# A change to a kernel

A Trainium2 kernel in Tile. Each change is traced through the code before it is run; then its result is given, and at the end why.

## The inputs

From the reference program:

~~~python
D_MODEL = 1024
BATCH = 1
SEQ = 256
DEPTH = 2
D_CONV_A = 512
CONV_A_WIDTH = 3
D_CONV_B = 512
CONV_B_WIDTH = 31
N_HEADS = 16
HEAD_DIM = 64
D_ATTN = N_HEADS * HEAD_DIM
BLOCK_Q = 128
N_GROUPS = 4
EXPERTS_PER_GROUP = 8
N_EXPERTS = N_GROUPS * EXPERTS_PER_GROUP
TOP_K = 2
D_EXPERT = 512
ROW_CHUNK = 256
LN_EPS = 1e-5
DEEPNORM_ALPHA = (2 * DEPTH) ** 0.25
DEEPNORM_BETA = (8 * DEPTH) ** -0.25
N_EVEN = (DEPTH + 1) // 2
N_ODD = DEPTH // 2
D_IN_EVEN = 3 * D_CONV_A + 2 * D_CONV_B
D_MIX_EVEN = D_CONV_A + D_CONV_B
N_HEADS_2 = D_MODEL // HEAD_DIM
MOBA_HEADS = N_HEADS_2 // 2
DIL_HEADS = N_HEADS_2 - MOBA_HEADS
MOBA_BLOCK = 256
MOBA_TOPK = 3
MOBA_QCHUNK = 16
DIL_PAIRS = ((128, 1), (512, 4), (2048, 16))
DIL_BLOCK = 128
NSA_HEADS = N_HEADS_2
NSA_GROUPS = 4
NSA_HPG = NSA_HEADS // NSA_GROUPS
NSA_CMP_LEN = 32
NSA_CMP_STRIDE = 16
NSA_CMP_HIDDEN = 2 * HEAD_DIM
NSA_SEL_BLOCK = 64
NSA_SEL_TOPN = 16
NSA_WINDOW = 512
NSA_WIN_BLOCK = 128
NSA_QCHUNK = 32
def setup_inputs(seed=0):
    out = dict(first_inputs(seed))
    for name, value in second_inputs(seed + 1).items():
        if name != "x":
            out[name + "_2"] = value
    return out
def setup_inputs(seed=0):
    import zlib
    import numpy as np
    out = dict(_drawn_inputs(seed))
    spreads = {}
    factors = {'even_conv_b_bias': 4.733,
     'even_norm_b_b': 8.0,
     'router_group_b': 8.0,
     'router_expert_b': 7.54,
     'norm_mix_2': 8.0,
     'norm_ffn_2': 5.122,
     'norm_ple_2': 200.0,
     'qn_moba_2': 8.0,
     'kn_moba_2': 8.0,
     'qn_dil_2': 8.0,
     'kn_dil_2': 8.0,
     'qn_nsa_2': 8.0,
     'kn_cmp_2': 88.179,
     'kn_slc_2': 8.0,
     'kn_win_2': 8.0,
     'cmp_k_pos_2': 8.0,
     'cmp_k_b1_2': 64.0,
     'cmp_k_b2_2': 170.788,
     'cmp_v_pos_2': 23.47,
     'cmp_v_b1_2': 200.0,
     'cmp_v_b2_2': 64.0}
    for name, (base, spread) in spreads.items():
        noise = np.random.default_rng([zlib.crc32(name.encode()), seed]).standard_normal(out[name].shape)
        drawn = base * np.exp(spread * noise) if base else spread * noise
        out[name] = jnp.asarray(drawn.astype(out[name].dtype))
    for name, factor in factors.items():
        out[name] = (out[name] * factor).astype(out[name].dtype)
    return out
~~~

## The kernel

This version passes the check below. Parts that the changes do not touch are left out, as marked.

~~~python
import heapq
from collections import deque
from contextlib import ExitStack
import numpy as np
import concourse.bass as bass
import concourse.tile as tile
from concourse import mybir
from concourse._compat import with_exitstack
F32 = mybir.dt.float32
F32R = mybir.dt.float32r
BF = mybir.dt.bfloat16
I32 = mybir.dt.int32
AF = mybir.ActivationFunctionType
OP = mybir.AluOpType
AX = mybir.AxisListType
PSUM = bass.MemoryType.PSUM
DRAM = bass.MemoryType.DRAM
SEQ = 256
# ... lines 19 to 52 left out
def tile_kernel(ctx: ExitStack, tc: tile.TileContext, A, out, first=0, last=9):
    nc = tc.nc
    V, S, G, T, Q = nc.vector, nc.scalar, nc.gpsimd, nc.tensor, nc.sync
    NA, NB, NC, ND = 7, 6, 4, 3
    const = ctx.enter_context(tc.tile_pool(name="const", bufs=1))
    sm = ctx.enter_context(tc.tile_pool(name="sm", bufs=2))
# ... lines 59 to 63 left out
    def bank():
        return psum.tile([128, 512], F32, name="ps", tag="ps")
# ... lines 66 to 186 left out
    for i, sh, cut in halves:
# ... lines 188 to 264 left out
    def vector_loads(vr):
        lo, hi = (0 if first < 4 else 8), (14 if last > 3 else 8)
# ... lines 267 to 282 left out
        G.affine_select(trib, ones_t, [[1, 128]], OP.is_gt, 0.0, base=0, channel_multiplier=-1)
# ... lines 284 to 288 left out
        G.iota(iot, [[1, 32]], base=1, channel_multiplier=0, allow_small_or_imprecise_dtypes=True)
    jdent = None
    if last > 3:
        qgain = const.tile([128, 8], F32, name="qgain")
# ... lines 293 to 326 left out
        ps = bank()
        for _ in range(n if first < 4 else 0):
            T.matmul(ps, onesb, onesb[:, None, :].to_broadcast([128, 4, 128]), start=True, stop=True)
    def mm3(ps, lh, ll, rh, rl, start, stop, **kw):
        T.matmul(ps, lh, rh, start=start, stop=False, **kw)
        T.matmul(ps, lh, rl, start=False, stop=False, **kw)
        T.matmul(ps, ll, rh, start=False, stop=stop, **kw)
    def feat_unit(xh, xl, opening=False):
        ps = bank()
# ... lines 336 to 349 left out
        ps = bank()[:, 0:256]
# ... lines 351 to 355 left out
        ps = bank()
# ... lines 357 to 371 left out
        V.tensor_scalar(t, src, scale, eps, op0=OP.mult, op1=OP.add)
        r = sm.tile([128, n], F32, name=name + "r")
        G.tensor_tensor(out=r, in0=t, in1=expo[:, :n], op=OP.pow)
# ... lines 375 to 384 left out
    class Rows:
        def __init__(self, c):
            self.c = c
            self.st = sm.tile([128, 2, 6], F32, name="lnst")
            self.src = [x[:, c, n * 512:(n + 1) * 512] for n in range(2)]
        def add(self, n, ps):
# ... lines 391 to 412 left out
        ps = bank()
# ... lines 414 to 444 left out
    def conv_mix():
        mp = rt["pool"]
        with tc.tile_pool(name="cm", bufs=1, reuse_waits="tile") as cp:
# ... lines 448 to 525 left out
            for i in range(2):
                pc = feat_unit(xh, xl)
                sc = cp.tile([128, 2, SEQ], F32, name="sc", tag="sg")
# ... lines 529 to 699 left out
    def moe(layer):
        stage = 2 * layer + 1
        with tc.tile_pool(name="wd", bufs=ND, reuse_waits="tile") as wd, \
                tc.tile_pool(name="mg", bufs=2, reuse_waits="tile") as mg:
# ... lines 704 to 737 left out
            def weigh(g):
# ... lines 739 to 745 left out
                S.activation(dwt.rearrange("p a b -> p (a b)"), ps, AF.Copy)
# ... lines 747 to 768 left out
            def down(e):
# ... lines 770 to 782 left out
                for c in range(4):
                    S.activation(y4s[q][32 * ee:32 * ee + 32, c * 256:(c + 1) * 256], pd[32 * c:32 * c + 32, 0:256],
                                 AF.Copy)
# ... lines 786 to 801 left out
            def row_norm(t, n):
                q = slice(n * 512, (n + 1) * 512)
                for j, op in ((0, OP.mult), (1, OP.add)):
                    ps = bank()
                    T.matmul(ps, ident[0:2, j:j + 1].to_broadcast([2, 128]), t[0:2, q], start=True, stop=True)
                    for c in range(2):
                        V.tensor_tensor(out=x[:, c, q], in0=x[:, c, q], in1=ps, op=op)
            def overflow():
                pos, wt = rt["pos"], rt["wt"]
                rv = nc.values_load(rt["flag"], min_val=0, max_val=SEQ)
                with tc.If(rv > CAP):
# ... lines 813 to 817 left out
                    xt = [hl.tile([128, 4, SEQ], F32, name="xt", tag="h") for _ in range(2)]
# ... lines 819 to 826 left out
                    with tc.For_i(0, NE, 1) as ei:
# ... lines 828 to 830 left out
                        for j in range(4):
# ... lines 832 to 838 left out
                            for n in range(2):
                                Q.dma_start(wdt, wdv[:, j, n * 512:(n + 1) * 512])
                                for c in range(2):
                                    T.matmul(py, hh[:, c * 128:(c + 1) * 128], wdt, start=True, stop=True)
                                    o = x[:, c, n * 512:(n + 1) * 512]
                                    V.scalar_tensor_tensor(o, py, wcol[:, c, :], o, op0=OP.mult, op1=OP.add)
            gathered(0, 0, rt["first"])
            early = None
            if last > 3 and layer == 0:
                early = block2_consts(*[hl.tile([128, D], F32, name="consts", tag="l") for _ in range(2)])
# ... lines 849 to 886 left out
            dst = [x[:, c, :] for c in range(2)] if last == stage or stage == 1 else \
                [hl.tile([128, D], F32, name="xn", tag="h") for _ in range(2)]
# ... lines 889 to 916 left out
    def stick_mix():
        with tc.tile_pool(name="st", bufs=1, reuse_waits="tile") as cp, \
                tc.tile_pool(name="stw", bufs=2, reuse_waits="tile") as cw:
            xh, xl, yh, yl = take_c()
            identb = cp.tile([128, 128], BF, name="identb")
            G.affine_select(identb, ones_t, [[-1, 128]], OP.is_equal, 0.0, base=0, channel_multiplier=1)
            neg = cw.tile([128, 128], F32, name="neg", tag="kt", bufs=1)
            G.memset(neg, -BIG)
            negb = cp.tile([128, 128], BF, name="negb")
            G.affine_select(negb, neg, [[-1, 128]], OP.is_ge, 0.0, base=0, channel_multiplier=1)
            none = cp.tile([128, 1], F32R, name="none")
            G.memset(neg, -1.0)
            G.tensor_copy(none, neg[:, 0:1])
# ... lines 930 to 937 stand in the diff
                vs = [turned(c, kq) for kq in range(2)]
                warm(5 if c == 0 else 8)
                xf = [cw.tile([128, 4, 128], F32, name="xf", tag=t, bufs=3 if c else 1)
                      for t in (("sp", "sp") if c else ("vt", "kt"))]
                for i in range(4):
                    S.activation(xf[0][:, i, :], vs[0][:, i, :], AF.Identity, scale=g(i), bias=b(i))
                    V.tensor_scalar(xf[1][:, i, :], vs[1][:, i, :], g(4 + i), b(4 + i), op0=OP.mult, op1=OP.add)
                for kq in range(2):
                    s = (slice(None), slice(4 * kq, 4 * kq + 4), slice(c * 128, (c + 1) * 128))
                    S.activation(xh[s], xf[kq], AF.Copy)
                    (V if c else G).tensor_tensor(out=xl[s], in0=xf[kq], in1=xh[s].bitcast(F32), op=OP.subtract)
            split_to(here[0] + 3)
            gb = []
            def end_load(name, n):
                gb.append(cp.tile([128, 512], F32, name="gb"))
                Q.dma_start(gb[-1], flat(A[name], n * 512, [[0, 128], [1, 512]]))
            def end_norm(n, op):
                v = x[:, :, n * 512:(n + 1) * 512]
                V.tensor_tensor(out=v, in0=v, in1=gb[-1][:, None, :].to_broadcast([128, 2, 512]), op=op)
            end_load("ln_ffn_g", 0)
            for i, (n, name, op) in enumerate(((0, "ln_ffn_g", OP.mult), (0, "ln_ffn_b", OP.add),
                                               (1, "ln_ffn_g", OP.mult), (1, "ln_ffn_b", OP.add))):
                if i:
                    later(3 * i + 9, lambda name=name, n=n: end_load(name, n))
                later(3 * i + 11, lambda n=n, op=op: end_norm(n, op))
            later(5, rt["prep"])
            def zmm(o, l, r, start=False, stop=False):
                T.matmul(o, l, r, start=start, stop=stop, skip_group_check=True)
            def attn(hg, qt, kt, vt):
                st = {}
                def scores(m):
# ... lines 969 to 977 stand in the diff
                        S.activation(sp[:, a:a + n], z[:, 0:n], AF.Abs)
                    S.activation(sp, sp, AF.Exp, scale=-1.0)
                    S.activation(sp, sp, AF.Ln, bias=ones_t[:, 0:1])
                    for z, a, n in ((z0, 0, 512), (z1, 512, 256)):
                        V.scalar_tensor_tensor(sp[:, a:a + n], z[:, 0:n], 0.0, sp[:, a:a + n], op0=OP.max, op1=OP.add)
                    st[m] = (z0, z1, sp)
                def parts(m):
                    sp = st[m][2]
                    sh = cw.tile([128, 768], F32R, name="sh")
                    S.activation(sh, sp, AF.Copy)
                    sl = cw.tile([128, 768], F32R, name="sl", tag="sp", bufs=3)
                    V.tensor_tensor(out=sl, in0=sp, in1=sh.bitcast(F32), op=OP.subtract)
                    st[m] = st[m][:2] + (sh, sl)
                def sums(m):
                    z0, z1, sh, sl = st[m]
                    z0v = z0.rearrange("p (r t) -> p r t", r=2)
                    for v in (sh, sl):
                        zmm(z0, ntri, v[:, 0:512])
                        zmm(z0v[:, :, 128:256], nones, v[:, 512:768].rearrange("p (r t) -> p r t", r=2),
                            stop=v is not sh)
                        zmm(z1[:, 0:256], ntri, v[:, 512:768], stop=v is not sh)
                    a = cw.tile([128, 768], F32, name="a", tag="sp", bufs=3)
                    S.activation(a[:, 0:512], z0, AF.Exp)
                    S.activation(a[:, 512:768], z1[:, 0:256], AF.Exp)
                    st[m] = a
                def values(m):
                    a = st[m]
                    po = bank()
                    for i in range(2):
                        for r in range(2):
                            f = slice(m * 128 + r * 64, m * 128 + r * 64 + 64)
                            if i == 0:
                                T.matmul(po[64 * r:64 * r + 64, 0:256], vt[:, 0, f], a[:, r * 256:(r + 1) * 256],
                                         start=True, stop=False)
                            else:
                                T.matmul(po[64 * r:64 * r + 64, 128:256], vt[:, 1, f],
                                         a[:, 512 + r * 128:640 + r * 128], start=False, stop=True)
                    k = 2 * hg + m
                    S.activation(yh[:, k, :], po[:, 0:256], AF.Copy)
                    V.tensor_tensor(out=yl[:, k, :], in0=po[:, 0:256], in1=yh[:, k, :].bitcast(F32), op=OP.subtract)
                for n, f in STICK:
                    for m in range(2):
# ... lines 1020 to 1029 stand in the diff
                ps = tok_unit(xh, xl)
                vt = cw.tile([128, 2, 256], F32, name="vt", bufs=1)
                V.tensor_copy(vt.rearrange("p a b -> p (a b)"), ps)
                attn(hg, qt, kt, vt)
            give_c(3)
            mixer_out(yh, yl, 1)
    xt2 = x.rearrange("p c d -> p (c d)").rearrange("p (k t) -> p k t", k=8)
    class Norm:
        def __init__(self, pool, tag, i, late):
            self.pool, self.g = pool, fv(NORM + i)
            self.squares = {2: (0,), 4: (1, 2, 3)} if late else {u + 1: (u,) for u in range(4)}
            self.h = pool.tile([128, 8, SEQ], F32R, name="xh", tag=tag + "h")
            self.l = pool.tile([128, 8, SEQ], F32R, name="xl", tag=tag + "l")
            self.sum = pool.tile([128, SEQ], F32, name="ssum")
        def put(self, u, alone=False):
            if u < 4:
                for k in (2 * u, 2 * u + 1):
                    if alone and u % 2:
                        V.tensor_scalar(self.h[:, k, :], xt2[:, k, :], self.g(k), None, op0=OP.mult)
                    else:
                        S.activation(self.h[:, k, :], xt2[:, k, :], AF.Copy, scale=self.g(k))
# ... lines 1051 to 1056 left out
            for v in self.squares.get(u, ()):
                sq = self.pool.tile([128, 2, SEQ], F32, name="sq", bufs=2)
                S.activation(sq, xt2[:, 2 * v:2 * v + 2, :], AF.Square)
                if v == 0:
                    G.tensor_tensor(out=self.sum, in0=sq[:, 0, :], in1=sq[:, 1, :], op=OP.add)
                elif v == 3:
                    self.sums = [self.sum, sq[:, 0, :], sq[:, 1, :]]
                else:
                    for m in range(2):
                        G.tensor_tensor(out=self.sum, in0=self.sum, in1=sq[:, m, :], op=OP.add)
# ... lines 1067 to 1075 left out
        def spread(self):
            self.rb = self.pool.tile([128, SEQ], F32, name="rb")
            ps = bank()
            for c in range(2):
                rc = self.pool.tile([128, 128], F32, name="rc", bufs=2)
                V.tensor_copy(rc, self.r[:, c:c + 1].to_broadcast([128, 128]))
                T.transpose(ps[:, c * 128:(c + 1) * 128], rc, ident)
            S.activation(self.rb, ps[:, 0:256], AF.Copy)
    def enter(norm):
        g, b = fv(LN_FFN_G + 1), fv(LN_FFN_B + 1)
        rows_ = rt.get("rows")
        if rows_ is None:
            rows_ = [hl.tile([128, D], F32, name="xn", tag="l") for _ in range(2)]
# ... lines 1089 to 1091 left out
        for c in range(2):
            vs = [turned(c, kq, rows_) for kq in range(2)]
            warm(8)
            for j in range(8):
# ... lines 1096 to 1099 left out
                elif k < 4:
                    S.activation(o, v, AF.Identity, scale=g(k), bias=b(k))
                else:
                    V.tensor_scalar(o, v, g(k), b(k), op0=OP.mult, op1=OP.add)
        for u in range(5):
            norm.put(u, True)
    def leave(u, pool):
        ps = bank()
# ... lines 1108 to 1113 left out
        S.activation(o[:, 0, :], v[:, 0, :], AF.Copy)
# ... lines 1115 to 1117 left out
    def add_unit(u, ps, nxt):
        V.tensor_tensor(out=xt2[:, 2 * u:2 * u + 2, :], in0=xt2[:, 2 * u:2 * u + 2, :],
                        in1=ps.rearrange("p (m t) -> p m t", m=2), op=OP.add)
        nxt(u)
    def feat_out(yh, yl, nxt):
        pss = [bank() for _ in range(4)]
        def part(u, h, l, c0, ks):
            for m in range(2):
                q = slice(c0 + m * 128, c0 + m * 128 + 128)
                for i, k in enumerate(ks):
# ... lines 1128 to 1145 left out
    def head_norm(pool, ps, norm, name):
# ... lines 1147 to 1150 left out
        V.tensor_reduce(out=ss, in_=sq.rearrange("p (c h d) -> p c h d", c=2, h=4), axis=AX.X, op=OP.add)
        V.tensor_tensor(out=ss, in0=ss, in1=norm.rq[:, :, None].to_broadcast([128, 2, 4]), op=OP.mult)
        V.tensor_scalar(ss, ss, RMS_EPS, None, op0=OP.add)
        rr = sm.tile([128, 2, 4], F32, name="hrs")
        G.tensor_tensor(out=rr, in0=ss, in1=expo[:, 0:8].rearrange("p (c h) -> p c h", c=2), op=OP.pow)
        o = pool.tile([128, 2, 256], F32, name=name, tag="tk", bufs=2)
        def scale():
            V.tensor_tensor(out=rr, in0=rr, in1=norm.r[:, :, None].to_broadcast([128, 2, 4]), op=OP.mult)
            for c in range(2):
                V.tensor_tensor(out=o[:, c, :].rearrange("p (h d) -> p h d", h=4), in0=v[:, c],
                                in1=rr[:, c, :, None].to_broadcast([128, 4, 64]), op=OP.mult)
        return o, scale
    def turn_heads(o, perm, swap):
        ps = bank()
        for m in range(2):
            for c in range(2):
# ... lines 1167 to 1175 stand in the diff
            S.activation(o[:, c, :], ps[:, c * 256:(c + 1) * 256], AF.Copy, scale=r[:, c:c + 1])
        return o
    def bias_load(dst, which, h0, n):
        for hf in range(2):
            S.dma_start(dst[:, :, hf * 128:(hf + 1) * 128],
                        flat(lines, (which * 16 + h0) * 512 + (1 - hf) * 128, [[1, 128], [512, n], [1, 128]]))
    PARTS = ((256, 128), (0, 256))
    class Pair:
        def __init__(self, pool, scores, starts, biases, gate, values):
            self.pool, self.scores, self.starts, self.biases = pool, scores, starts, biases
            self.gate, self.values = gate, values
        def a(self):
# ... lines 1188 to 1191 left out
            for r in range(2):
                for c, (a, n) in enumerate(PARTS):
                    V.tensor_tensor_reduce(out=s[:, r, a:a + n], in0=banks[r][:, self.starts[c]:self.starts[c] + n],
                                           in1=self.biases[r][:, 0:n], scale=1.0, scalar=3e38, op0=OP.add,
                                           op1=OP.min, accum_out=m[:, r, c:c + 1])
            for r in range(2):
                for c, (a, n) in enumerate(PARTS):
                    S.activation(s[:, r, a:a + n], s[:, r, a:a + n], AF.Exp, scale=-1.0, bias=m[:, r, c:c + 1],
                                 accum_out=l[:, r, c:c + 1])
        def b(self):
            l, s = self.l, self.s
            V.reciprocal(l, l)
            if self.gate is not None:
                V.tensor_tensor(out=l, in0=l, in1=self.gate, op=OP.mult)
            for r in range(2):
                for c, (a, n) in enumerate(PARTS):
                    V.tensor_scalar(s[:, r, a:a + n], s[:, r, a:a + n], l[:, r, c:c + 1], None, op0=OP.mult)
        def c(self):
            o = self.p = self.pool.tile([128, 2, 384], F32, name="pT", bufs=2)
            for r in range(2):
                pt = bank()
                for i, a in enumerate((256, 128, 0)):
                    T.transpose(pt[:, i * 128:(i + 1) * 128], self.s[:, r, a:a + 128], jdent)
                S.activation(o[:, r, :], pt[:, 0:384], AF.Copy)
        def d(self):
            self.values(self.p)
    def pv(po, vt, fs, p, start, stop, **kw):
        for i in range(2):
            for r in range(2):
                q = slice(64 * r, 64 * r + 64)
                if i == 0:
                    T.matmul(po[q, 0:256], vt[:, 0, fs[r]], p[:, r, 0:256], start=start, stop=False, **kw)
                else:
                    T.matmul(po[q, 128:256], vt[:, 1, fs[r]], p[:, r, 256:384], start=False, stop=stop, **kw)
    def heads_out(yh, yl, k, po):
        S.activation(yh[:, k, :], po[:, 0:256], AF.Copy)
        V.tensor_tensor(out=yl[:, k, :], in0=po[:, 0:256], in1=yh[:, k, :].bitcast(F32), op=OP.subtract)
# ... lines 1229 to 1249 stand in the diff
                        heads_out(yh, yl, 2 * hg + m, po)
                    t = Pair(cw, scores, (256, 0), [bias[:, 2 * m + r, :] for r in range(2)], None, values)
                    n = m + (hg < 3)
                    later(1 + n, t.a)
                    later(2 + n, t.b)
                    later(4 + n, t.c)
                    later(5 + n, t.d)
            later(2, cur.stats)
            if sl:
                later(8, sl["go"])
            def bias_of(hg):
                bias = cw.tile([128, 4, 256], F32, name="bias")
                bias_load(bias, 0, 4 * hg, 4)
                return bias
            bias = bias_of(0)
            for hg in range(4):
                dil = hg // 2
# ... lines 1267 to 1273 stand in the diff
                kt = cw.tile([128, 2, 256], F32, name="kT")
                def turn_k(kn=kn, kt=kt, dil=dil):
                    S.activation(kt, turn_heads(kn, ident, True), AF.Copy, scale=qgain[:, 3 + dil:4 + dil])
                later(2 + (hg < 3), turn_k)
                vt = scaled_values(cw, tok_unit(xh, xl), cur.r, "vt")
                attn(hg, kt, vt, bias)
                if hg < 3:
                    bias = bias_of(hg + 1)
# ... lines 1282 to 1284 left out
    def ffn(cp, cw, i, cur, nxt, extra):
        xh, xl = cur.h, cur.l
        acc = [bank() for _ in range(4)]
        act = {}
        def down(f, after=None):
            ah, al = act.pop(f)
            if after:
                hs = [half(), half(2)]
                for u in range(4):
                    for m in range(2 * u, 2 * u + 2):
                        q = slice(m * 128, (m + 1) * 128)
# ... lines 1296 to 1302 left out
            for k in range(2):
                h, l = half()
                for m in range(8):
                    q = slice(m * 128, (m + 1) * 128)
# ... lines 1307 to 1313 left out
        for f in range(NF):
# ... lines 1315 to 1317 left out
            rbv = cur.rb[:, None, :].to_broadcast([128, 2, SEQ])
            a = cw.tile([128, 2, SEQ], F32, name="act")
# ... lines 1320 to 1325 left out
            ah = cw.tile([128, 2, SEQ], F32R, name="ah")
            al = cw.tile([128, 2, SEQ], F32R, name="al")
            S.activation(ah, a, AF.Copy)
# ... lines 1329 to 1335 left out
    class Ple:
# ... lines 1337 to 1340 left out
        def turn(self):
# ... lines 1342 to 1346 left out
            self.h = self.pool.tile([128, 2, SEQ], F32R, name="ph")
            self.l = self.pool.tile([128, 2, SEQ], F32R, name="pl")
            v = ps.rearrange("p (k t) -> p k t", k=2)
            S.activation(self.h, v, AF.Copy)
            V.tensor_tensor(out=self.l, in0=v, in1=self.h.bitcast(F32), op=OP.subtract)
        def project(self):
            self.pp = self.pool.tile([128, 8, SEQ], F32, name="pp")
            hs = [half(), half(2)]
            for u in range(4):
                ps = bank()
                for m in range(2):
                    q = slice((2 * u + m) * 128, (2 * u + m + 1) * 128)
# ... lines 1359 to 1361 left out
                S.activation(self.pp[:, 2 * u:2 * u + 2, :], ps.rearrange("p (m t) -> p m t", m=2), AF.Copy)
    def ple(cp, cw, pl, cur, nxt):
# ... lines 1364 to 1368 left out
        def gate(k, ps):
            g = gs[k] = cw.tile([128, SEQ], F32, name="act")
            V.tensor_tensor(out=g, in0=cur.rb, in1=ps, op=OP.mult)
            S.activation(g, g, AF.Sigmoid)
        def finish(k):
            g, o = gs.pop(k), xt2[:, k, :]
            V.tensor_tensor(out=g, in0=g, in1=pl.pp[:, k, :], op=OP.mult)
            V.tensor_tensor(out=o, in0=o, in1=g, op=OP.add)
# ... lines 1377 to 1384 left out
            if k:
                finish(k - 1)
            on_pool[0] = k % 2 == 1
            tick()
        on_pool[0] = False
        finish(7)
        nx(4)
    def nsa_mix(bp, sl, cur, nxt):
# ... lines 1393 to 1401 stand in the diff
            cb = cp.tile([128, 2, 16, 16], F32, name="cb")
            kst = cp.tile([128, 4, 272], F32, name="kst")
            kwt = cp.tile([128, 4, 256], F32, name="kwt")
            vc = cp.tile([128, 4, 64], F32, name="vc")
            gate = cp.tile([128, 2, 16, 3], F32, name="gate")
            pc = [cp.tile([128, 2, 4, 32], F32, name=f"pc{i}") for i in range(2)]
            for i in range(2):
                G.memset(pc[i], 0.0)
            G.memset(cb[:, :, 15, :], BIG)
# ... lines 1411 to 1416 left out
            def pairs(n, t):
                kp = cw.tile([128, 5, 128], F32, name="kp" + n, tag="sS", bufs=3)
                G.memset(kp[:, 4, :], 0.0)
                v = turn_heads(t, ident, False).rearrange("p m (t b) -> p b m t", b=2)
                for q in range(2):
                    S.activation(kp[0:64, q:4:2, :], v[64 * q:64 * q + 64, 0], AF.Copy)
# ... lines 1423 to 1427 left out
            def hidden(n):
# ... lines 1429 to 1434 left out
                V.tensor_tensor(out=b1[n], in0=b1[n], in1=ps[:, 60:61], op=OP.add)
                hid[n] = cp.tile([128, 4, 32], F32, name="hid" + n)
                G.memset(hid[n], 0.0)
                S.activation(hid[n][:, :, 0:15], ps[:, 0:60].rearrange("p (g c) -> p g c", g=4),
                             AF.Gelu_apprx_tanh, bias=b1[n])
            def cmp_k():
# ... lines 1441 to 1443 left out
                V.tensor_tensor(out=kc, in0=ps[:, 0:64], in1=b2["k"], op=OP.add)
# ... lines 1445 to 1449 left out
                V.tensor_scalar(kcd, kc[:, None, :].to_broadcast([128, 2, 64]), rr, None, op0=OP.mult)
                kept["kcd"] = kcd
            def cmp_k2():
                ps = bank()
                T.transpose(ps[:, 0:128], kept["kcd"].rearrange("p a d -> p (a d)"), ident)
                V.tensor_scalar(kst[:, :, 256:272], ps[:, 0:128].rearrange("p (g c) -> p g c", g=4)[:, :, 0:16],
                                qgain[:, 5:6], None, op0=OP.mult)
            def cmp_v0():
                kept["hd4"] = cw.tile([128, 4, 4, 32], F32, name="hd4", tag="pT", bufs=2)
                V.tensor_copy(kept["hd4"], hid["v"][:, :, None, :].to_broadcast([128, 4, 4, 32]))
            def cmp_v():
# ... lines 1461 to 1465 left out
                V.tensor_tensor(out=vc, in0=ps[:, 0:256].rearrange("p (g d) -> p g d", g=4),
                                in1=b2["v"][:, None, :].to_broadcast([128, 4, 64]), op=OP.add)
            def bias_of(g):
                bias = cw.tile([128, 4, 256], F32, name="bias")
# ... lines 1470 to 1472 left out
            for n in ("k", "v"):
                t = scaled_values(cw, tok_unit(xh, xl), cur.r, "ct", tag="tk")
# ... lines 1475 to 1480 left out
            for j, dst in enumerate((kst, kwt)):
                kn, ks = head_norm(cw, tok_unit(xh, xl), cur, "kn")
                later(1, ks)
                def turn_k(j=j, dst=dst, kn=kn):
                    ps = turn_heads(kn, ident, True)
                    for q in range(2):
                        gn = qgain[64 * q:64 * q + 64, 6 + j:7 + j]
                        S.activation(dst[0:64, q:4:2, 0:256], ps[64 * q:64 * q + 64], AF.Copy, scale=gn)
# ... lines 1489 to 1493 left out
            def gates():
# ... lines 1495 to 1497 left out
                for c in range(2):
                    S.activation(rc[:, c, :], ps[:, c * 48:(c + 1) * 48], AF.Sigmoid, scale=cur.r[:, c:c + 1])
            def gates2():
                ps = bank()
                T.matmul(ps[:, 0:96], jdent, rc.rearrange("p c n -> p (c n)"), start=True, stop=True)
                V.tensor_copy(gate.rearrange("p c h b -> p (c h b)"), ps[:, 0:96])
            def gate_unit():
# ... lines 1505 to 1508 left out
                S.activation(gt[64:112], ps[64:112, 0:256].rearrange("p (c t) -> p c t", c=2), AF.Copy)
                tick()
                later(1, gates)
                later(2, gates2)
            steps = []
            def step():
                i = step.n
                step.n += 1
                for j, f in ((i, "a"), (i - 1, "b"), (i - 2, "c"), (i - 3, "d")):
                    if 0 <= j < len(steps):
# ... lines 1519 to 1550 stand in the diff
                def values(p, m, b):
                    if b == "s":
                        st["po", m] = bank()
                    po = st["po", m]
                    pv(po, vals[b == "w"], [f, f], p, b == "s", False)
                    if (m, b) == (1, "s"):
                        cmp2()
                    if b == "w":
                        for r in range(2):
                            hh = 2 * m + r
                            T.matmul(po[64 * r:64 * r + 64, 0:256], vc[32 * hh:32 * hh + 32, g, :],
                                     st["pct"][32 * hh:32 * hh + 32, :], start=False, stop=True)
                        heads_out(yh, yl, 2 * g + m, po)
                def cmp1():
                    scm = st["scm"]
# ... lines 1566 to 1568 left out
                    V.tensor_tensor(out=scm, in0=scm, in1=mn[:, :, :, None].to_broadcast([128, 4, 2, 16]),
                                    op=OP.subtract)
                    S.activation(scm, scm, AF.Exp, scale=-1.0)
                    st["cmp"] = True
                def cmp1b():
                    scm = st["scm"]
                    l = sm.tile([128, 4, 2], F32, name="cl")
                    V.tensor_reduce(out=l, in_=scm, axis=AX.X, op=OP.add)
# ... lines 1577 to 1582 left out
                    for i in range(2):
                        V.tensor_tensor(out=pcg[:, 1 - i, :, 0:16], in0=scm[:, :, i, :],
                                        in1=l[:, :, i, None].to_broadcast([128, 4, 16]), op=OP.mult)
                def cmp2():
                    ps = bank()
                    for c in range(2):
                        T.transpose(ps[:, c * 128:(c + 1) * 128], pc[g % 2][:, c].rearrange("p h c -> p (h c)"), jdent)
                    pct = cw.tile([128, 256], F32, name="pct", bufs=1)
                    S.activation(pct, ps[:, 0:256], AF.Copy)
                    st["pct"] = pct
                for m, b in ((0, "s"), (1, "s"), (0, "w"), (1, "w")):
                    def scores(m=m, b=b):
                        if (m, b) == (1, "w"):
                            cmp1b()
                        return slc(m) if b == "s" else win(m)
                    steps.append(Pair(cw, scores, (272, 0) if b == "s" else (256, 0),
                                      [bias[:, 2 * m + r, :] for r in range(2)], gate_of(m, 1 if b == "s" else 2),
# ... lines 1600 to 1606 stand in the diff
                qs, turn_q = q_unit(g)
                later(2, qs)
                later(3, turn_q)
            for j in range(2):
                vals.append(scaled_values(cp, tok_unit(xh, xl), cur.r, f"val{j}"))
                later(1, step)
            on_pool[0] = True
            for g in (2, 3):
                qs, turn_q = q_unit(g)
# ... lines 1616 to 1618 left out
                qs()
# ... lines 1620 to 1631 left out
    def small_loads(pool):
        sl = {n: {} for n in ("pos", "w2", "b1", "b2")}
        todo = []
        for n in ("k", "v"):
            for key, shape, src in (("pos", [16, 128], A[f"cmp_{n}_pos_2"][0].rearrange("(l b) d -> l (b d)", b=2)),
# ... lines 1637 to 1639 left out
                sl[key][n] = pool.tile(shape, F32, name="c" + key + n)
                todo.append((sl[key][n], src))
# ... lines 1642 to 1644 left out
        sl["go"] = go
        return sl
    def second_block():
        nonlocal jdent, sm
        with tc.tile_pool(name="b2", bufs=1, reuse_waits="tile") as bp, tc.tile_pool(name="sm2", bufs=2) as sm:
            jdent = bp.tile([128, 128], F32, name="jdent")
            G.affine_select(jdent, ones_t, [[1, 128]], OP.is_equal, 0.0, base=-127, channel_multiplier=1)
# ... lines 1652 to 1666 left out
            if first > 3:
                with tc.tile_pool(name="b2c", bufs=1) as cp:
# ... lines 1669 to 1673 left out
            sl = small_loads(bp) if last >= 7 else None
            if s0 > 4 and sl:
                sl["go"]()
            if s0 == 4:
                cur = ab_mix(bp, cur, nxt(4), sl)
            for i, base in ((0, 5), (1, 8)):
                if base == 8 and s0 <= 7 <= last:
                    cur = nsa_mix(bp, sl, cur, nxt(7))
                if s0 <= base + 1 and last >= base:
                    with tc.tile_pool(name="ff", bufs=1, reuse_waits="tile") as cp, \
                            tc.tile_pool(name="ffw", bufs=2, reuse_waits="tile") as cw:
                        pl = Ple(cp, i) if last > base else None
                        if s0 <= base:
                            on_pool[0] = False
                            cur = ffn(cp, cw, i, cur, nxt(base), [(12, pl.turn)] if pl else [])
                        else:
                            pl.turn()
                        if pl:
                            cur2 = []
                            def nx1():
                                cur2.append(nxt(base + 1)())
                                return cur2[0].put
                            ple(cp, cw, pl, cur, nx1)
# ... lines 1697 to 1727 left out
def kernel(**inputs):
# ... lines 1729 to 1738 left out
    for i, (shape, dtype) in enumerate(_OUTS):
        outs.append(nc.dram_tensor(f"out_{i}_dram", shape, mybir.dt.from_np(np.dtype(dtype)),
# ... lines 1741 to 1745 left out
~~~

## The check

Each version is built for the chip and then run in the instruction-level simulator with its race detector on. The run must end, and the outputs must be finite and agree with the reference within bounds. A version can fail by a data race, a semaphore race, a deadlock, NaN or inf, wrong values, a read of memory that it has not written, or a refusal by the build. The simulator fills memory that was never written with NaN and refuses most reads of bytes that still belong to an earlier tile. Tile gives a tile its slot at its first write; tiles of one tag take their slots in the order in which the code first writes them, while other ready work may be reordered; a deadlock over slots is found when the kernel is built.

## Change 1, to the kernel above

~~~diff
--- before.py
+++ after.py
@@ -930,8 +930,6 @@
             nones = none.to_broadcast([128, 128])
             ntri = cp.tile([128, 128], F32R, name="ntri")
             G.affine_select(ntri, neg, [[-1, 128]], OP.is_ge, 0.0, base=0, channel_multiplier=1)
-            qz = cp.tile([128, 2, 2, SEQ], F32, name="qz")
-            G.memset(qz, 0.0)
             g, b = fv(LN_FFN_G + 0), fv(LN_FFN_B + 0)
             warm(6)
             for c in range(2):
@@ -969,9 +967,11 @@
                     z0, z1 = bank(), bank()
                     z0v = z0.rearrange("p (r t) -> p r t", r=2)
                     z1v = z1[:, 0:256].rearrange("p (r t) -> p r t", r=2)
-                    zmm(z0v, kt[:, m, 0:128], qt[:, m], start=True)
+                    for r in range(2):
+                        q, o = slice(64 * r, 64 * r + 64), slice(64 - 64 * r, 128 - 64 * r)
+                        zmm(z0v[:, r], kt[q, m, 0:128], qt[q, m, :], start=not r)
+                        zmm(z1v[:, 1 - r], kt[o, m, 128:256], qt[o, m, 128:256], start=not r)
                     zmm(z0v[:, :, 0:128], identb, negb[:, None, :].to_broadcast([128, 2, 128]))
-                    zmm(z1v, kt[:, m, 128:256], qt[:, m, :, 128:256], start=True)
                     zmm(z1v, identb, negb[:, None, :].to_broadcast([128, 2, 128]))
                     sp = cw.tile([128, 768], F32, name="sp", bufs=3)
                     for z, a, n in ((z0, 0, 512), (z1, 512, 256)):
@@ -1020,10 +1020,9 @@
                         later(n + m - (hg == 3), lambda f=f, m=m: dict(s=scores, p=parts, t=sums, v=values)[f](m))
             for hg in range(4):
                 ps = feat_unit(xh, xl, not hg)
-                qt = qz
-                v = ps.rearrange("p (m t) -> p m t", m=2)
-                S.activation(qt[0:64, :, 0, :], v[0:64], AF.Copy, scale=0.125)
-                V.tensor_scalar(qt[64:128, :, 1, :], v[64:128], 0.125, None, op0=OP.mult)
+                qt = cp.tile([128, 2, SEQ], F32, name="qt")
+                S.activation(qt[:, 0, :], ps[:, 0:256], AF.Copy, scale=0.125)
+                V.tensor_scalar(qt[:, 1, :], ps[:, 256:512], 0.125, None, op0=OP.mult)
                 ps = feat_unit(xh, xl)
                 kt = cw.tile([128, 2, SEQ], F32, name="kt", bufs=1)
                 V.tensor_copy(kt.rearrange("p a b -> p (a b)"), ps)
@@ -1167,9 +1166,17 @@
                 a = m * 256 + (1 - c if swap else c) * 128
                 T.transpose(ps[:, a:a + 128], o[:, c, m * 128:(m + 1) * 128], perm)
         return ps.rearrange("p (m t) -> p m t", m=2)
-    def put_q(qz, ps, gcol):
-        S.activation(qz[0:64, :, 0, :], ps[0:64], AF.Copy, scale=qgain[0:64, gcol:gcol + 1])
-        V.tensor_scalar(qz[64:128, :, 1, :], ps[64:128], qgain[64:128, gcol:gcol + 1], None, op0=OP.mult)
+    def put_q(qt, ps, gcol):
+        S.activation(qt[:, 0, :], ps[:, 0], AF.Copy, scale=qgain[:, gcol:gcol + 1])
+        V.tensor_scalar(qt[:, 1, :], ps[:, 1], qgain[:, gcol:gcol + 1], None, op0=OP.mult)
+    def two_heads(qt, kt, n):
+        bk = [bank(), bank()]
+        for a, lo in ((0, 0), (n, 128)):
+            for r in range(2):
+                q = slice(64 * r, 64 * r + 64)
+                T.matmul(bk[r][:, a:a + n - lo], qt[q, 0:128] if lo else qt[q, 128:256], kt[q, lo:n],
+                         start=True, stop=True)
+        return bk
     def scaled_values(pool, ps, r, name, **kw):
         o = pool.tile([128, 2, 256], F32, name=name, **kw)
         for c in range(2):
@@ -1229,21 +1236,14 @@
     def ab_mix(bp, cur, nxt, sl):
         with tc.tile_pool(name="ab", bufs=1, reuse_waits="tile") as cp, \
                 tc.tile_pool(name="abw", bufs=2, reuse_waits="tile") as cw:
-            qz = cp.tile([128, 2, 2, SEQ], F32, name="qz")
-            G.memset(qz, 0.0)
+            qt = cp.tile([128, 2, SEQ], F32, name="qt")
             yh = bp.tile([128, 8, SEQ], F32R, name="yh", tag="qh")
             yl = bp.tile([128, 8, SEQ], F32R, name="yl", tag="ql")
             xh, xl = cur.h, cur.l
             def attn(hg, kt, vt, bias):
                 for m in range(2):
                     def scores(m=m):
-                        bk = []
-                        for r in range(2):
-                            sc = bank()
-                            T.matmul(sc[:, 0:256], qz[:, m, r, 128:256], kt[:, m, :], start=True, stop=True)
-                            T.matmul(sc[:, 256:384], qz[:, m, r, 0:128], kt[:, m, 128:256], start=True, stop=True)
-                            bk.append(sc)
-                        return bk
+                        return two_heads(qt[:, m, :], kt[:, m, :], 256)
                     def values(p, m=m):
                         po = bank()
                         pv(po, vt, [slice(m * 128 + r * 64, m * 128 + r * 64 + 64) for r in range(2)], p, True, True)
@@ -1267,7 +1267,7 @@
                 qn, qs = head_norm(cw, tok_unit(xh, xl), cur, "qn")
                 later(1, qs)
                 def turn_q(qn=qn, dil=dil):
-                    put_q(qz, turn_heads(qn, jdent, False), dil)
+                    put_q(qt, turn_heads(qn, jdent, False), dil)
                 later(4 if not hg else 3, turn_q)
                 kn, ks = head_norm(cw, tok_unit(xh, xl), cur, "kn")
                 later(1, ks)
@@ -1393,9 +1393,7 @@
         with tc.tile_pool(name="ns", bufs=1, reuse_waits="tile") as cp, \
                 tc.tile_pool(name="nsw", bufs=2, reuse_waits="tile") as cw:
             pos, w2, b1, b2 = [sl[n] for n in ("pos", "w2", "b1", "b2")]
-            qz = [cp.tile([128, 2, 2, SEQ], F32, name=f"qz{i}") for i in range(2)]
-            for i in range(2):
-                G.memset(qz[i], 0.0)
+            qts = [cp.tile([128, 2, SEQ], F32, name=f"qt{i}") for i in range(2)]
             xh, xl = cur.h, cur.l
             yh = bp.tile([128, 8, SEQ], F32R, name="yh", tag="ph")
             yl = bp.tile([128, 8, SEQ], F32R, name="yl", tag="pl")
@@ -1519,32 +1517,23 @@
                         getattr(steps[j], f)()
             step.n = 0
             def plan(g, bias):
-                qt = qz[g % 2]
+                qt = qts[g % 2]
                 f = slice(g * 64, (g + 1) * 64)
                 st = {}
                 def gate_of(m, b):
                     hd = 4 * g + 2 * m
                     return gate[:, :, hd:hd + 2, b].rearrange("p c h -> p h c")
                 def slc(m):
-                    bk = []
+                    bk = two_heads(qt[:, m, :], kst[:, g, :], 272)
                     if not m:
                         st["scm"] = cw.tile([128, 4, 2, 16], F32, name="scm", bufs=1)
-                    for r in range(2):
-                        sc = bank()
-                        T.matmul(sc[:, 0:272], qt[:, m, r, 128:256], kst[:, g, :], start=True, stop=True)
-                        T.matmul(sc[:, 272:416], qt[:, m, r, 0:128], kst[:, g, 128:272], start=True, stop=True)
-                        bk.append(sc)
+                    for r, sc in enumerate(bk):
                         V.tensor_tensor(out=st["scm"][:, 2 * m + r],
                                         in0=sc[:, 224:512].rearrange("p (c t) -> p c t", c=2)[:, :, 32:48],
                                         in1=cb[:, :, :, 4 * g + 2 * m + r], op=OP.add)
                     return bk
                 def win(m):
-                    bk = []
-                    for r in range(2):
-                        sc = bank()
-                        T.matmul(sc[:, 0:256], qt[:, m, r, 128:256], kwt[:, g, :], start=True, stop=True)
-                        T.matmul(sc[:, 256:384], qt[:, m, r, 0:128], kwt[:, g, 128:256], start=True, stop=True)
-                        bk.append(sc)
+                    bk = two_heads(qt[:, m, :], kwt[:, g, :], 256)
                     if m == 0:
                         cmp1()
                     return bk
@@ -1600,7 +1589,7 @@
                                       lambda p, m=m, b=b: values(p, m, b)))
             def q_unit(g):
                 qn, qs = head_norm(cw, tok_unit(xh, xl), cur, "qn")
-                return qs, lambda: put_q(qz[g % 2], turn_heads(qn, jdent, False), 2)
+                return qs, lambda: put_q(qts[g % 2], turn_heads(qn, jdent, False), 2)
             gate_unit()
             for g in range(2):
                 plan(g, bias_of(g))
~~~

### Trace

1. The hunks, in order.
- `stick_mix` setup: `qz` and `G.memset(qz, 0.0)` are removed.
- `scores` of `stick_mix`: two K=128 matmuls become four K=64 matmuls into banks `z0` and `z1`, with `start=not r`.
- `hg` loop: `qt` is a new [128, 2, 256] tile per trip in `cp` (bufs=1), written from `ps` by ScalarE and VectorE.
- `put_q` splits by `m`, not by partition half. The new `two_heads` issues four K=64 matmuls into two banks.
- `ab_mix`: `qz` becomes `qt` with no memset, and `scores` calls `two_heads(..., 256)`.
- `turn_q` passes `qt`.
- `nsa_mix`: `qts` replaces `qz`, with no memset.
- `slc` and `win` call `two_heads` with n=272 and n=256.
- `q_unit` passes `qts[g % 2]`.

2. Does an unwritten byte of `qt` get read without the memset? In `stick_mix`, `S.activation(qt[:, 0, :], ps[:, 0:256], ...)` and `V.tensor_scalar(qt[:, 1, :], ps[:, 256:512], ...)` cover 128 partitions × 2 × 256. `put_q` covers the same through `ps[:, 0]` and `ps[:, 1]`. The old zero halves are not part of the new shape, so no read needs them. SBUF shrinks from 4 KiB to 2 KiB per tile per partition.

3. New neighbours on one PSUM bank: ScalarE reads columns 0:256 and VectorE reads 256:512 of `ps`, both on all partitions. Before, they read partitions 0:64 and 64:128. The Trainium skill (PSUM — Partial Sum Buffer) states that two engines on one bank × quadrant collide, reads included. Both accesses are to one tile on two engines, and Tile serialises such a same-bank pair. `heads_out` is ordered by data, but this pair rests on that bank tracking, which closes it.

4. `scores` of `stick_mix`, run by hand for m=0. TensorE receives:
- A, r=0: `z0v[:, 0]` = z0 columns 0:256, operands on partitions 0:64, start=True.
- B, r=0: `z1v[:, 1]` = z1 columns 128:256, `o` = 64:128, start=True.
- C, r=1: `z0v[:, 1]` = z0 columns 256:512, partitions 64:128, start=False.
- D, r=1: `z1v[:, 0]` = z1 columns 0:128, `o` = 0:64, start=False.
- E and F: the `identb` mask matmuls, K=128, onto z0 and z1.
The trips m=1 and hg=1..3 have the same shape with other banks.

5. Are the heads placed as before? The old `qt[:, m, r]` was nonzero only on partitions 64r:64r+64, so slot r held head r. A and C put head 0 and head 1 in z0 slots 0 and 1. B puts the head of partitions 64:128 in z1 slot 1, and D puts the head of 0:64 in slot 0. The placement matches, and the scale 0.125 is kept.

6. Do the start flags give right sums? The output has M=128 (`kt[q, m, 0:128]`), so all four quadrants are written. A clears the written-bits of the whole bank z0 and sets columns 0:256. C finds 256:512 clear and overwrites. E adds onto 0:128 and 256:384, both set. B clears z1 and sets 128:256, D overwrites 0:128, and F adds on 0:256. The later `zmm` calls in `sums` add on columns that are all set. `skip_group_check=True` stands in `zmm`. Values are right when executed in order.

7. Are the operands legal? In each matmul `kt` and `qt` start at the same partition, 0 or 64, with K=64 and fp32 on both sides. The output is at most 256 fp32 columns in one bank. The passing code already issues a K=32 matmul from partition `32 * hh`; here the start partitions 0 and 64 are among the allowed tile positions.

8. Do two row tiles write one bank? A uses rows 0:64 of the array and C uses rows 64:128, and both write tile `z0`, the same bank, on all 128 partitions. B (rows 64:128) and D (rows 0:64) both write `z1`. The Trainium skill (PSUM — Partial Sum Buffer) states that different row tiles may not access one bank at the same time, that software must synchronise them, and that two such writes into one bank × quadrant raise the collision error. Disjoint columns do not help, since the unit is bank × quadrant.

9. What orders C after A? Tile gives two TensorE instructions on one PSUM tile queue order only, and that does not suffice across row tiles of one tiling mode that write one bank × quadrant; a safe form is one PSUM tile per row tile. C reads `kt` and `qt`, both written before A, so C has no input to wait for that A had not already waited for. The only instruction between them is B. The Trainium skill (TensorE: Matmul & The Clock Gate) states that matmuls start and end in program order, while those on different row groups overlap with starts a few ns apart. B runs on rows 64:128 beside A. C shares B's row group and follows it, but B streams 128 columns and A streams 256, so C can start while A is still writing z0. Completion in order says that B ends no earlier than A; it does not hold back the start of C. The crossing of `q` and `o` separates adjacent instructions only. No semaphore lies between A and C, nor between B and D. This is a bank conflict between unordered writes.

10. A check against the passing code: `T.matmul(po[64 * r:..., 0:256], vc[32 * hh:...], ...)` has two row tiles in one bank `po`, but r=0 writes partitions 0:64 and r=1 writes 64:128, which are different quadrants. That case is not the one in step 8.

11. `two_heads`: `bk[r]` receives only row tile r, so each row tile has its own bank. For n=256: columns 0:256 from `qt[q, 128:256]` and `kt[q, 0:256]`, then 256:384 from `qt[q, 0:128]` and `kt[q, 128:256]`. For n=272: 0:272, then 272:416 with `kst[q, g, 128:272]`. Both match the removed lines. The second start=True clears bits only, and nothing accumulates. Two banks were live together before as well.

12. Does `kst` hold the key on both halves? The old K=128 matmul read all 128 partitions of `kst[:, g, :]`, with head r meeting partitions 64r:64r+64, which is what `kt[q, ...]` reads now. The writer of partitions 64:128 is in lines left out.

13. The per-trip `qt` with bufs=1: the write for hg+1 needs the release after the `scores` reads of hg. The old single `qz` needed those reads traced before the next write too, or its values would have been wrong. That gives the same order, so no new slot cycle shows; `STICK` is left out.

14. Weighing. Values, coverage, space and `two_heads` close. The one open fault is in `scores` of `stick_mix`: A and C into `z0`, and B and D into `z1`, come from different row tiles with queue order alone, first met at hg=0, m=0. The forecast is a PSUM bank conflict reported as a race; a pass remains possible if the intervening matmul counts as sufficient separation.

Verdict before the run: it fails with a data race (chance of passing: 30 in 100).

### Result

The version failed with a data race.

~~~text
PsumBankConflict: PSUM bank conflict (core 0): PE WRITE(ps_4663) and the earlier PE WRITE(ps_4663) both use PSUM bank 7, partitions 0-31, and nothing orders them: the earlier instruction is PE instruction #2776 and engine PE is only synchronized with PE instructions through #2695. PSUM collision: two Tensor Engine matmuls from different row tiles (stationary operands at SBUF partitions 0 and 64, tiling mode 64x128) write the same PSUM bank quadrant (partitions 0-127 and 0-127) without ordering. The PE array runs different row tiles of one tiling mode concurrently; on trn2 this is NRT error 1004 (PSUM_COLLISION) at 4 or more fp32 columns per matmul and silently wrong sums at 1-2 columns.
Prior Instruction I-4665 :  PE Matmult wait:S[DVE_49]>=397 out=[dt.float32@ps_4663_set:[[512, 128], [1, 256]]] in=[dt.float32@qt_4502_set:[[512, 64], [1, 256]], dt.float32@kt_4564_set:[[512, 64], [1, 128]]] start_tensor_calc=True stop_tensor_calc=False tile_size=(64, 128) tile_position=(0, 0) 
Current Instruction I-4667 :  PE Matmult out=[dt.float32@ps_4663_set+256:[[512, 128], [1, 256]]] in=[dt.float32@qt_4502_set+32768:[[512, 64], [1, 256]], dt.float32@kt_4564_set+32768:[[512, 64], [1, 128]]] start_tensor_calc=False stop_tensor_calc=False tile_size=(64, 128) tile_position=(64, 0) 
~~~

## Trying a fix

Steps 8 and 9 found it. I-4665 is matmul A, I-4667 is C: `ps_4663` is `z0`, tile positions (0, 0) and (64, 0), bank 7, no wait on C. B and D repeat it in `z1`. The repair gives each head its own bank.

~~~diff
--- before.py
+++ after.py
@@ -966,18 +966,17 @@
                 def scores(m):
                     z0, z1 = bank(), bank()
-                    z0v = z0.rearrange("p (r t) -> p r t", r=2)
-                    z1v = z1[:, 0:256].rearrange("p (r t) -> p r t", r=2)
-                    for r in range(2):
-                        q, o = slice(64 * r, 64 * r + 64), slice(64 - 64 * r, 128 - 64 * r)
-                        zmm(z0v[:, r], kt[q, m, 0:128], qt[q, m, :], start=not r)
-                        zmm(z1v[:, 1 - r], kt[o, m, 128:256], qt[o, m, 128:256], start=not r)
-                    zmm(z0v[:, :, 0:128], identb, negb[:, None, :].to_broadcast([128, 2, 128]))
-                    zmm(z1v, identb, negb[:, None, :].to_broadcast([128, 2, 128]))
+                    for r, z in enumerate((z0, z1)):
+                        q = slice(64 * r, 64 * r + 64)
+                        zmm(z[:, 0:256], kt[q, m, 0:128], qt[q, m, :], start=True)
+                        zmm(z[:, 256:384], kt[q, m, 128:256], qt[q, m, 128:256])
+                    for z in (z0, z1):
+                        zmm(z.rearrange("p (r t) -> p r t", r=2)[:, :, 0:128], identb,
+                            negb[:, None, :].to_broadcast([128, 2, 128]))
                     sp = cw.tile([128, 768], F32, name="sp", bufs=3)
-                    for z, a, n in ((z0, 0, 512), (z1, 512, 256)):
+                    for z, a, n in ((z0, 0, 384), (z1, 384, 384)):
                         S.activation(sp[:, a:a + n], z[:, 0:n], AF.Abs)
                     S.activation(sp, sp, AF.Exp, scale=-1.0)
                     S.activation(sp, sp, AF.Ln, bias=ones_t[:, 0:1])
-                    for z, a, n in ((z0, 0, 512), (z1, 512, 256)):
+                    for z, a, n in ((z0, 0, 384), (z1, 384, 384)):
                         V.scalar_tensor_tensor(sp[:, a:a + n], z[:, 0:n], 0.0, sp[:, a:a + n], op0=OP.max, op1=OP.add)
                     st[m] = (z0, z1, sp)
@@ -991,13 +990,11 @@
                 def sums(m):
                     z0, z1, sh, sl = st[m]
-                    z0v = z0.rearrange("p (r t) -> p r t", r=2)
                     for v in (sh, sl):
-                        zmm(z0, ntri, v[:, 0:512])
-                        zmm(z0v[:, :, 128:256], nones, v[:, 512:768].rearrange("p (r t) -> p r t", r=2),
-                            stop=v is not sh)
-                        zmm(z1[:, 0:256], ntri, v[:, 512:768], stop=v is not sh)
+                        for z, c in ((z0, 0), (z1, 384)):
+                            zmm(z[:, 0:384], ntri, v[:, c:c + 384])
+                            zmm(z[:, 128:256], nones, v[:, c + 256:c + 384], stop=v is not sh)
                     a = cw.tile([128, 768], F32, name="a", tag="sp", bufs=3)
-                    S.activation(a[:, 0:512], z0, AF.Exp)
-                    S.activation(a[:, 512:768], z1[:, 0:256], AF.Exp)
+                    S.activation(a[:, 0:384], z0[:, 0:384], AF.Exp)
+                    S.activation(a[:, 384:768], z1[:, 0:384], AF.Exp)
                     st[m] = a
                 def values(m):
@@ -1008,9 +1005,9 @@
                             f = slice(m * 128 + r * 64, m * 128 + r * 64 + 64)
                             if i == 0:
-                                T.matmul(po[64 * r:64 * r + 64, 0:256], vt[:, 0, f], a[:, r * 256:(r + 1) * 256],
+                                T.matmul(po[64 * r:64 * r + 64, 0:256], vt[:, 0, f], a[:, r * 384:r * 384 + 256],
                                          start=True, stop=False)
                             else:
                                 T.matmul(po[64 * r:64 * r + 64, 128:256], vt[:, 1, f],
-                                         a[:, 512 + r * 128:640 + r * 128], start=False, stop=True)
+                                         a[:, r * 384 + 256:r * 384 + 384], start=False, stop=True)
                     k = 2 * hg + m
                     S.activation(yh[:, k, :], po[:, 0:256], AF.Copy)
~~~

Each bank now receives one 64-row tile, then K=128 matmuls, as `po` already mixes K=128 with K=32. The first start clears the bank, so columns 256:384 are overwritten and the masks add. Two banks and 768 columns remain, and every read stops at column 384. The new risks are a slip in the per-head layout and a 128-column F32R matmul with `nones`. `two_heads`, not yet reached, already separates its row tiles. A pass is likely. Chance of passing: 86 in 100.

The patched version passed the check.

The pass confirms that one bank per head cures the fault with no wait added in the code, and that `two_heads`, which the failing run had not reached, holds; the patched version was not run on a chip. The change's K=64 matmuls stay. Given up are the crossed row tiles of `q` and `o`, and the single `nones` matmul over both heads becomes two of 128 columns. The new `sp` layout and this split were tested only together.

## Why change 1 failed

The rule is in the message and in the Trainium skill (PSUM — Partial Sum Buffer): different row tiles of one tiling mode must not write one bank × quadrant unless software orders them. Before the change, the zero-padded `qz` allowed one K=128 matmul over all rows, so no second row tile wrote `z0` or `z1`.

A chip is exposed as well: message and skill page agree on error 1004 from 4 fp32 columns up, and these writes have 128 or 256. This sequence on a chip is not run.

The trace in hindsight. Steps 8 and 9 decided it and hold. The doubt of step 14 is settled for the check: the detector does not count the intervening matmul as separation. The message reports the missing order and does not measure the timing that step 9 describes. The pair B and D was not reported, and the patched version lacks it. "First met at hg=0, m=0" holds for m=0, since the operand offsets 0 and 32768 lack the 256 that m=1 would add; hg=0 is likely, but the message does not name it. Steps 12 and 13 rested on left-out lines (the `kst` upper half, `STICK`). The last sentence of step 12 is too broad: the printed `V.tensor_scalar(kst[:, :, 256:272], ...)` of `cmp_k2` writes columns 256:272 on all 128 partitions, so only the writer of columns 0:256 on partitions 64:128 is left out. The patched version keeps those accesses, the shared-bank reads of step 3 and `two_heads`, and passes the check. The sums of step 6, in the layout of the failing version, were not confirmed by any run.

To carry over. When a K=128 matmul on a zero-padded operand is split into K=64 matmuls from partitions 0 and 64, list the bank and output partitions of each one. Two row tiles of one tiling mode must not write one bank × quadrant on queue order alone, even at disjoint columns or with another matmul between them.
